# A change to a kernel

A Trainium2 kernel in raw Bass. Each change is traced through the code before it is run; then its result is given, and at the end why.

## The inputs

From the reference program:

~~~python
D_MODEL = 1024
BATCH = 1
SEQ = 256
DEPTH = 2
N_MIXERS = 2
D_FF = 2816
NORM_EPS = 1e-6
N_NORMS = 6
MACARON_WEIGHT = 0.5
GLA_HEADS = 4
GLA_DK = D_MODEL // 2
GLA_DV = D_MODEL
GLA_HK = GLA_DK // GLA_HEADS
GLA_HV = GLA_DV // GLA_HEADS
GLA_RANK = 16
GLA_GATE_NORMALIZER = 16.0
GLA_CHUNK = 64
GLA_IN = 2 * GLA_DK + 2 * GLA_DV + GLA_RANK
SSD_EXPAND = 2
SSD_DI = SSD_EXPAND * D_MODEL
SSD_HEADDIM = 64
SSD_HEADS = SSD_DI // SSD_HEADDIM
SSD_STATE = 128
SSD_GROUPS = 8
SSD_HPG = SSD_HEADS // SSD_GROUPS
SSD_CONV = 4
SSD_CHUNK = 64
SSD_CONV_DIM = SSD_DI + 2 * SSD_GROUPS * SSD_STATE
SSD_IN = SSD_DI + SSD_CONV_DIM + SSD_HEADS
kernel_name = 'hybrid_gla_ssd_macaron_sandwich'
_drawn_inputs = setup_inputs
def setup_inputs(seed: int = 0) -> dict:
    key = jax.random.key(seed)
    ks = jax.random.split(key, 20)
    f32 = jnp.float32
    n_gla = (DEPTH + 1) // 2
    n_ssd = DEPTH // 2
    def nrm(k, shape, scale):
        return jax.random.normal(k, shape, f32) * scale
    x = nrm(ks[0], (BATCH, SEQ, D_MODEL), 1.0)
    ffn_w_gate = nrm(ks[1], (DEPTH, 2, D_MODEL, D_FF), D_MODEL ** -0.5)
    ffn_w_up = nrm(ks[2], (DEPTH, 2, D_MODEL, D_FF), D_MODEL ** -0.5)
    ffn_w_down = nrm(ks[3], (DEPTH, 2, D_FF, D_MODEL), D_FF ** -0.5)
    norm_gain = 1.0 + nrm(ks[4], (DEPTH, N_NORMS, D_MODEL), 0.05)
    gla_w_in = nrm(ks[5], (n_gla, D_MODEL, GLA_IN), D_MODEL ** -0.5)
    gla_w_gk2 = nrm(ks[6], (n_gla, GLA_RANK, GLA_DK), GLA_RANK ** -0.5)
    gla_b_gk = nrm(ks[7], (n_gla, GLA_DK), 0.1)
    gla_norm = 1.0 + nrm(ks[8], (n_gla, GLA_DV), 0.05)
    gla_w_out = nrm(ks[9], (n_gla, GLA_DV, D_MODEL), GLA_DV ** -0.5)
    ssd_w_in = nrm(ks[10], (n_ssd, D_MODEL, SSD_IN), D_MODEL ** -0.5)
    ssd_conv_w = nrm(ks[11], (n_ssd, SSD_CONV, SSD_CONV_DIM), SSD_CONV ** -0.5)
    ssd_conv_b = nrm(ks[12], (n_ssd, SSD_CONV_DIM), 0.05)
    dt0 = jnp.exp(jax.random.uniform(ks[13], (n_ssd, SSD_HEADS), f32, math.log(1e-3), math.log(0.1)))
    ssd_dt_bias = dt0 + jnp.log(-jnp.expm1(-dt0))
    ssd_A_log = jnp.log(jax.random.uniform(ks[14], (n_ssd, SSD_HEADS), f32, 1.0, 16.0))
    ssd_D = 1.0 + nrm(ks[15], (n_ssd, SSD_HEADS), 0.1)
    ssd_norm = 1.0 + nrm(ks[16], (n_ssd, SSD_DI), 0.05)
    ssd_w_out = nrm(ks[17], (n_ssd, SSD_DI, D_MODEL), SSD_DI ** -0.5)
    return {'x': x, 'ffn_w_gate': ffn_w_gate, 'ffn_w_up': ffn_w_up, 'ffn_w_down': ffn_w_down,
            'norm_gain': norm_gain, 'gla_w_in': gla_w_in, 'gla_w_gk2': gla_w_gk2, 'gla_b_gk': gla_b_gk,
            'gla_norm': gla_norm, 'gla_w_out': gla_w_out, 'ssd_w_in': ssd_w_in, 'ssd_conv_w': ssd_conv_w,
            'ssd_conv_b': ssd_conv_b, 'ssd_dt_bias': ssd_dt_bias, 'ssd_A_log': ssd_A_log, 'ssd_D': ssd_D,
            'ssd_norm': ssd_norm, 'ssd_w_out': ssd_w_out}
def setup_inputs(seed=0):
    import zlib
    import numpy as np
    out = dict(_drawn_inputs(seed))
    spreads = {}
    factors = {}
    for name, (base, spread) in spreads.items():
        noise = np.random.default_rng([zlib.crc32(name.encode()), seed]).standard_normal(out[name].shape)
        drawn = base * np.exp(spread * noise) if base else spread * noise
        out[name] = __import__('jax').numpy.asarray(drawn.astype(out[name].dtype))
    for name, factor in factors.items():
        out[name] = (out[name] * factor).astype(out[name].dtype)
    return out
~~~

## The kernel

This version passes the check below. Parts that the changes do not touch are left out, as marked.

~~~python
from contextlib import ExitStack
import concourse.bass as bass
from concourse import mybir
ALU = mybir.AluOpType
ACT = mybir.ActivationFunctionType
F32 = mybir.dt.float32
F32R = mybir.dt.float32r
I32 = mybir.dt.int32
P = 128
T = 256
NT = T // P
D = 1024
# ... lines 13 to 16 left out
NF = D_FF // UW
EPS = 1e-6
CH = 64
HPG = 4
# ... lines 21 to 38 left out
PHASES = [("ffn", 0, 0), ("gla", 0, 0), ("ffn", 0, 1), ("ffn", 1, 0), ("ssd", 0, 0), ("ffn", 1, 1)]
# ... lines 40 to 44 left out
def out_unit(g, n, n0):
    if isinstance(g, int) and g == n - 1:
        return SLOT_P3, n + n0[SLOT_P3]
    return SLOT_O, g + n0[SLOT_O]
# ... lines 49 to 64 left out
def first_use(phase):
    ahead = {"ffn": (0, 0, 0, 0), "gla": (-1, -1, 0, 0), "ssd": (-1, -1, -1, 1)}[PHASES[phase][0]]
# ... lines 67 to 82 left out
class Links:
# ... lines 84 to 88 left out
    def start(self, ins):
        self.k += 1
        ins.then_inc(self.sem, 1)
# ... lines 92 to 94 left out
        self.before = self.base + self.k
# ... lines 96 to 99 left out
def trunk(nc, x, ffn_w_gate, ffn_w_up, ffn_w_down, norm_gain, gla_w_in, gla_w_gk2, gla_b_gk,
          gla_norm, gla_w_out, ssd_w_in, ssd_conv_w, ssd_conv_b, ssd_dt_bias, ssd_A_log, ssd_D,
          ssd_norm, ssd_w_out, out):
    with ExitStack() as ctx:
# ... lines 104 to 111 left out
        hT = sb("hT", [P, 2, 2, 2, T], F32R)
# ... lines 113 to 124 left out
        zs = sb("zs", [P, NT, 256])
        vs = sb("vs", [P, NT, 256])
        yn = sb("yn", [P, NT, 256])
# ... lines 128 to 149 left out
        ps = ctx.enter_context(nc.psum_tensor("ps", [P, 8, 512], F32))
# ... lines 151 to 161 left out
        NEG = DA
        A, B, C, E = 4, 5, 6, 7
        GG0, GS0, GB0 = 32, 40, 56
        loaded = [sem(f"loaded{s}") for s in range(4)]
        hi_done = [sem(f"hi_done{s}") for s in range(4)]
        lo_done = [sem(f"lo_done{s}") for s in range(4)]
# ... lines 168 to 200 left out
        y_done, y_sq, y_out, yn_done = sem("y_done"), sem("y_sq"), sem("y_out"), sem("yn_done")
        zs_done, zn_out = sem("zs_done"), sem("zn_out")
        yT_mm, yT_hi, yT_lo = sem("yT_mm"), sem("yT_hi"), sem("yT_lo")
# ... lines 204 to 208 left out
        def _(sp):
# ... lines 210 to 213 left out
            def load_cols(slot, w, col, count):
                dst = raw[:, slot, :].rearrange("p (k n) -> p k n", k=KD)
                src = cols(w, at(col))
                if count is not None:
                    sp.wait_ge(lo_done[slot], count)
# ... lines 219 to 221 left out
            def load_two(slot, w, col0, col1, count):
                dst = raw[:, slot, :].rearrange("p (k c n) -> p k c n", k=KD, c=2)
                starts = at(col0), at(col1)
                if count is not None:
                    sp.wait_ge(lo_done[slot], count)
                for c, col in enumerate(starts):
                    sp.dma_start(dst[:, :, c, :], cols(w, col, P)).then_inc(loaded[slot], 16)
            def load_rows(slot, w, row, count):
                dst = raw[:, slot, :].rearrange("p (j n) -> p j n", j=2)
                starts = at(row), at(row + P)
                if count is not None:
                    sp.wait_ge(lo_done[slot], count)
# ... lines 234 to 245 left out
            def load_first(ph, slot):
# ... lines 247 to 249 left out
                if kind == "ffn":
                    wg, wu = ffn_w_gate[layer, which], ffn_w_up[layer, which]
                    for s in range(2):
                        if used_before(ph, s):
                            sp.wait_ge(lo_done[s], used_before(ph, s))
# ... lines 255 to 418 left out
        def _(act):
            def hi(slot, count):
# ... lines 421 to 423 left out
                act.activation(ws[:, slot, 0, :], raw[:, slot, :], ACT.Copy).then_inc(hi_done[slot], 1)
            def hi_last(n, n0):
                act.wait_ge(loaded[SLOT_P3], (n + n0[SLOT_P3]) * 32)
                act.wait_ge(tile_mm[SLOT_P1], (n + n0[SLOT_P1]) * 2)
                act.activation(ws[:, SLOT_P1, 0, :], raw[:, SLOT_P3, :], ACT.Copy).then_inc(hi_done[SLOT_P3], 1)
            def hi_out_last(n, n0):
                act.wait_ge(loaded[SLOT_P3], (n + 1 + n0[SLOT_P3]) * 32)
                act.wait_ge(tile_mm[SLOT_P3], (n - 1 + n0[SLOT_P3]) * 2)
                act.activation(ws[:, SLOT_P3, 0, :], raw[:, SLOT_P3, :], ACT.Copy).then_inc(hi_done[SLOT_P3], 1)
            def tiles_out(slot, count, banks, outs, done, scales=(1.0, 1.0)):
                for c in range(2):
                    act.wait_ge(tile_mm[slot], count * 2 + c + 1)
                    act.activation(outs[c], ps[:, banks + c, 0:T], ACT.Copy, scale=scales[c]).then_inc(done, 1)
# ... lines 437 to 448 left out
            def post_root(b, t):
# ... lines 450 to 452 left out
                act.activation(ROOT[t], SS[t][1], ACT.Sqrt, scale=1.0 / (D * w ** 2), bias=E0[t]).then_inc(root_post, 1)
            def pre_root(b, t):
# ... lines 455 to 460 left out
                act.activation(ROOTP[t], SP[t], ACT.Sqrt, scale=1.0 / D, bias=EPS_COL[1.0]).then_inc(root_pre, 1)
            def x_high(b, t, ks):
                for k in ks:
                    act.wait_ge(xnT, 8 * b + 4 * t + k // 2 + 1)
                    act.activation(xT[:, k, 0, t * P:(t + 1) * P], ps[:, A + k // 2, (k % 2) * P:(k % 2 + 1) * P],
                                   ACT.Copy, scale=gcol[:, 16 * b + k:16 * b + k + 1]).then_inc(xT_hi, 1)
            def gate_up_hi(unit, q, first=None):
# ... lines 468 to 475 left out
                if first is not None:
                    for s in range(2):
                        if used_before(first, s):
                            act.wait_ge(tile_mm[s], 2 * used_before(first, s))
                c = slice(q * QW, (q + 1) * QW)
                act.activation(ws[:, 0:2, 0, c], raw[:, 0:2, c], ACT.Copy).then_inc(gu_hi, 1)
            def gate(unit, t, bank):
                act.wait_ge(gu_mm, unit * 2 + t + 1)
                act.activation(fm[:, t, :], ps[:, bank + t, 0:UW], ACT.Silu, scale=RPRE[t]).then_inc(silu_g, 1)
            def hT_high(unit, t, par):
                act.wait_ge(hT_mm, unit * 2 + t + 1)
                act.activation(hT[:, par, :, 0, t * P:(t + 1) * P], ps[:, C + t, 0:T].rearrange("p (j n) -> p j n", j=2),
                               ACT.Copy).then_inc(h_hi, 1)
            def boundary(b):
# ... lines 490 to 493 left out
                if b == 0:
                    act.wait_ge(gains_T, 1)
                    act.activation(gcol[:, :], ps[:, 3, 0:12 * KD], ACT.Copy).then_inc(gains_done, 1)
# ... lines 497 to 512 left out
                if mixed:
# ... lines 514 to 518 left out
                    act.activation(sw[:, :, 0, 0:SSD_H], dtw[:, :, :], ACT.Copy).then_inc(small_hi, 1)
# ... lines 520 to 531 left out
            def ffn(ph):
# ... lines 533 to 559 left out
                if ph == 0:
                    act.wait_ge(cols_T, 1)
                    act.activation(pcol[:, :, :].rearrange("p a n -> p (a n)"), ps[:, 2, 0:256], ACT.Copy).then_inc(cols_done, 1)
                    act.wait_ge(params_in, 16 * 11)
                    act.activation(sw[:, :, 0, 0:GLA_RANK], lrw[:, :, :], ACT.Copy).then_inc(small_hi, 1)
# ... lines 565 to 568 left out
                last = units + NF - 1
# ... lines 570 to 579 left out
            def gla_start(ph, n0):
                unit = gate_units_before(ph)
                def pair_out(t):
                    act.wait_ge(gu_mm, unit * 2 + t + 1)
                    act.wait_ge(r_done, NT * ph + t + 1)
                    act.activation(zf[:, t, :], ps[:, t, 0:UW], ACT.Copy, scale=RPRE[t]).then_inc(p2_out, 1)
                    act.wait_ge(r_squared, 1)
                    act.activation(vs[:, t, :], ps[:, t, UW:2 * UW], ACT.Copy, scale=R2[:, t:t + 1]).then_inc(p3_out, 1)
# ... lines 588 to 590 left out
                act.activation(lrT, ps[0:GLA_RANK, C, 0:T], ACT.Copy).then_inc(small_out, 1)
# ... lines 592 to 612 left out
            def decays(g, heads=range(HPG)):
                act.wait_ge(cs_causal, g + 1)
                for h in heads:
                    for t in range(NT):
                        cols = exps[:, bass.ds(g * GROUP_COLS + (h * T + t * P), P)]
                        ins = act.activation(cols, cols, ACT.Exp, bias=dtv[:, NEG, t, bass.ds(g * HPG + h, 1)])
                if heads[-1] == HPG - 1:
                    ins.then_inc(decay_done, 1)
            def ssd_start(ph, n0):
                unit = gate_units_before(ph)
                def pair_out(t):
                    act.wait_ge(gu_mm, unit * 2 + t + 1)
                    act.activation(zf[:, t, :], ps[:, t, 0:UW], ACT.Copy).then_inc(p3_out, 1)
                    act.activation(zn[:, t, :], ps[:, t, UW:2 * UW], ACT.Copy).then_inc(zn_out, 1)
                def feature_out(slot, count, c, out, done):
                    act.wait_ge(tile_mm[slot], count * 2 + c + 1)
                    act.activation(out, ps[:, A + c, 0:T], ACT.Copy).then_inc(done, 1)
                act.wait_ge(small_mm, 2)
                act.activation(dtT, ps[0:SSD_H, 2, 0:T], ACT.Copy).then_inc(small_out, 1)
# ... lines 632 to 639 left out
                act.activation(csT, ps[0:SSD_H, E, 0:T], ACT.Copy).then_inc(cs_copied, 1)
# ... lines 641 to 655 left out
            def mixer(ph, kind, n):
# ... lines 657 to 660 left out
                def body(g, proj, scan, outp):
                    if not scan and not outp:
                        return
                    first = isinstance(g, int) and g == 1
                    paired_first = first and not ssd
                    ahead = isinstance(g, int) and g == n - 1
                    tail = scan and not proj
                    def gate_silu():
                        if not first:
                            if ssd:
                                act.wait_ge(y_done, g - 1)
                            else:
                                act.wait_ge(y_out, 2 * (g - 1 + G))
                        act.wait_ge(p3_out if ssd else p2_out, 2 * (g - 1 + G) + 2)
                        act.activation(zs[:, :, :], zf[:, :, :], ACT.Silu).then_inc(zs_done, 1)
                    def feature(o, c):
                        act.wait_ge(conv_step, 16 * o + (16 if c > 1 else 8))
# ... lines 678 to 685 stand in the diff
                        act.wait_ge(tile_mm[SLOT_P3], (o + n0[SLOT_P3]) * 2 + t + 1)
                        act.activation((zf if ssd else vs)[:, t, :], ps[:, bank, 0:T], ACT.Copy,
                                       scale=1.0 if ssd else R2[:, t:t + 1]).then_inc(p3_out, 1)
                    def y_root():
# ... lines 690 to 693 left out
                    if scan and not tail and not (ssd and first):
                        gate_silu()
                    if proj:
                        if not ssd:
                            act.wait_ge(feat_done, 4 * (g + G))
                        tiles_out(SLOT_P1, g + n0[SLOT_P1], A,
                                  [feat[:, c, CONV - 1:] if ssd else ca[:, c, :] for c in range(2)], p1_out)
                    def transposed(bank):
# ... lines 702 to 708 stand in the diff
                    if scan:
                        act.wait_ge(tok_T, g - 1 + G + 1)
                        if ssd:
                            if not first:
                                act.wait_ge(tok_mul, 4 * (g - 1))
                            act.activation(xtok[:, :, :].rearrange("p t n -> p (t n)"), ps[:, E, :],
                                           ACT.Copy).then_inc(tok_out, 1)
                        else:
                            act.activation(xw[:, 0, 0:P], ps[:, E, 0:P], ACT.Copy).then_inc(tok_out, 1)
                    if proj and not (first and ssd):
                        if first:
                            act.wait_ge(zs_done, 1)
                        elif ahead:
# ... lines 722 to 724 left out
                        if ssd and isinstance(g, int) and g == 2:
# ... lines 726 to 728 left out
                        tiles_out(SLOT_P2, g + n0[SLOT_P2], 0 if first else A,
                                  [feat[:, 2 + c, CONV - 1:] if ssd else zf[:, c, :] for c in range(2)], p2_out,
                                  (1.0, 1.0) if ssd else RPRE)
                    if scan and ssd:
                        act.wait_ge(e_mm, g - 1 + G + 1)
                        act.activation(bcb[:, :], ps[:, B if tail else C, 0:384], ACT.Copy).then_inc(e_out, 1)
                    if first and ssd:
                        hi(SLOT_P1, g + n0[SLOT_P1] + 1)
                        gate_silu()
                        act.wait_ge(zs_done, G + 1)
                        act.activation(zf[:, :, :], zn[:, :, :], ACT.Copy).then_inc(p3_out, 2)
                        decays(g)
                        tiles_out(SLOT_P2, g + n0[SLOT_P2], 0, [feat[:, 2 + c, CONV - 1:] for c in range(2)], p2_out)
                        act.wait_ge(y_done, g)
                        squares()
# ... lines 744 to 746 left out
                        hi(*out_unit(g - 1, n, n0))
                        return
                    if ahead and not ssd:
                        act.wait_ge(p2_out, 2 * (g + G) + 2)
                        act.activation(xtok, zf[:, :, :], ACT.Silu).then_inc(zs_done, 1)
                        act.activation(DUMMY, EPS_COL[1.0], ACT.Sqrt)
                        hi_out_last(n, n0)
                    if tail:
# ... lines 755 to 757 left out
                        transposed(C)
# ... lines 759 to 763 left out
                    elif proj and not ahead:
                        hi(SLOT_P1, g + n0[SLOT_P1] + 1)
                        hi(SLOT_P2, g + n0[SLOT_P2] + 1)
                    if ssd and proj:
                        decays(g)
                    if proj and ssd:
                        for c in range(2):
                            feature(g, c)
                    if proj and scan and not paired_first:
                        hi(*out_unit(g - 1, n, n0))
                    if proj and ssd:
                        feature(g, 2)
                    if scan:
                        act.wait_ge(off_mm, g - 1 + G + 1)
                    if proj and ssd:
                        feature(g, 3)
                    if ahead and ssd:
                        act.activation(DUMMY, EPS_COL[1.0], ACT.Sqrt)
# ... lines 782 to 788 stand in the diff
                        for q in range(0 if ssd else 1, 2):
                            gate_up_hi(gate_units_before(ph + 1), q, ph + 1)
                    if not scan:
                        for q in range(2, NQ):
                            gate_up_hi(gate_units_before(ph + 1), q, ph + 1)
                    if ahead:
                        p3_tile(g, 0, C)
                    elif proj:
                        tiles_out(SLOT_P3, g + n0[SLOT_P3], 2 if paired_first else C,
                                  [(zf if ssd else vs)[:, t, :] for t in range(2)], p3_out,
                                  (1.0, 1.0) if ssd else [R2[:, t:t + 1] for t in range(2)])
                    if paired_first:
                        hi(*out_unit(g - 1, n, n0))
# ... lines 802 to 817 left out
        def _(dve):
            step = Links(dve, dve_step)
            def lo(slot, count):
                dve.wait_ge(hi_done[slot], count + 1)
                low_part(slot, slice(0, UNIT)).then_inc(lo_done[slot], 1)
            def lo_last(count):
# ... lines 824 to 829 stand in the diff
            def rsqrt2(ss, width):
                m, y, a, mh = (sm[:, o:o + 2] for o in (16, 18, 20, 22))
                step(dve.tensor_scalar(m, ss, 1.0 / width, EPS, ALU.mult, ALU.add))
                step.start(dve.tensor_scalar(mh, m, -0.5, None, ALU.mult))
                step(dve.tensor_scalar(y.bitcast(I32), m.bitcast(I32), 1, None, ALU.logical_shift_right))
                step(dve.tensor_scalar(y.bitcast(I32), y.bitcast(I32), -1.0, MAGIC, ALU.mult, ALU.add))
                for _ in range(3):
                    for o, wait in ((0, step.start), (1, step)):
                        c = slice(o, o + 1)
# ... lines 839 to 842 left out
            def newton(y, mh, a, last):
                step(dve.scalar_tensor_tensor(out=a, in0=y, scalar=mh, in1=y, op0=ALU.mult, op1=ALU.mult))
                last(dve.scalar_tensor_tensor(out=y, in0=a, scalar=1.5, in1=y, op0=ALU.add, op1=ALU.mult))
            def gained(b, t, n):
# ... lines 847 to 850 left out
                c = slice(n * 512, (n + 1) * 512)
                dve.tensor_tensor(GAINED[t][:, c], ps[:, 2 * t + n, :], gpost[:, c], ALU.mult).then_inc(post_read, 1)
                if n == 0:
                    step.start(dve.tensor_scalar(ME0[t], SS[t][0], -0.5 / (D * w ** 2), -0.5 * EPS / w ** 2, ALU.mult, ALU.add))
            def post_root(b, t):
# ... lines 856 to 858 left out
                step.start(dve.tensor_scalar(MH[t], SS[t][1], -0.5 / (D * w ** 2), ME0[t], ALU.mult, ALU.add))
# ... lines 860 to 862 left out
            def x_update(b, t, n):
                c = slice(n * 512, (n + 1) * 512)
# ... lines 865 to 867 left out
            def pre_root(b, t):
                dve.wait_ge(sq_pre, NT * b + t + 1)
                step.start(dve.tensor_scalar(MHP[t], SP[t], -0.5 / D, -0.5 * EPS, ALU.mult, ALU.add))
                dve.wait_ge(root_pre, NT * b + t + 1)
                step(dve.reciprocal(RPRE[t], ROOTP[t]))
                newton(RPRE[t], MHP[t], TMPP[t], lambda ins: ins.then_inc(r_done, 1))
            def x_scaled(b, t):
                dve.wait_ge(r_done, NT * b + t + 1)
                for n in range(2):
                    c = slice(n * 512, (n + 1) * 512)
# ... lines 878 to 888 left out
            def gate_up_lo(unit, q):
                dve.wait_ge(gu_hi, unit * 4 + (q + 1))
                c = slice(q * QW, (q + 1) * QW)
                dve.tensor_tensor(ws[:, 0:2, 1, c], raw[:, 0:2, c], ws[:, 0:2, 0, c].bitcast(F32),
                                  ALU.subtract).then_inc(gu_lo, 1)
            def hidden(unit, t, bank):
                dve.wait_ge(silu_g, unit * 2 + t + 1)
                dve.scalar_tensor_tensor(out=fm[:, 2 + t, :], in0=ps[:, bank + t, UW:2 * UW], scalar=RPRE[t], in1=fm[:, t, :],
                                         op0=ALU.mult, op1=ALU.mult).then_inc(h_done, 1)
            def hT_low(unit, t, par):
                dve.wait_ge(h_hi, unit * 2 + t + 1)
                cs = slice(t * P, (t + 1) * P)
                dve.tensor_tensor(hT[:, par, :, 1, cs], ps[:, C + t, 0:T].rearrange("p (j n) -> p j n", j=2),
                                  hT[:, par, :, 0, cs].bitcast(F32), ALU.subtract).then_inc(hT_ready, 1)
# ... lines 903 to 955 left out
            def ffn(ph):
# ... lines 957 to 991 left out
                last = units + NF - 1
# ... lines 993 to 1002 left out
            def gla_start(ph, n0):
# ... lines 1004 to 1009 left out
                dve.tensor_tensor(lrT, lrT, ps[0:GLA_RANK, E, 0:T], ALU.mult).then_inc(lr_scaled, 1)
# ... lines 1011 to 1038 left out
            def decayed(g, count, which):
                dve.wait_ge(p1_out, count + 2)
                def part(o, to, of, n):
                    return dve.scalar_tensor_tensor(out=fm[:, o, to:to + n], in0=ca[:, o % 2, of:of + n],
                                                    scalar=1.0 if o % 2 else P ** -0.5,
                                                    in1=exps[:, bass.ds(g * T + (o * 1024 + of), n)],
                                                    op0=ALU.mult, op1=ALU.mult)
                for o in which:
                    if o < 2:
                        part(o, 0, 0, T).then_inc(feat_done, 1)
# ... lines 1049 to 1055 left out
            def convolution(g, c0):
                for k in range(CONV):
                    for j in range(2):
                        c = c0 + j
                        tile = 2 * g + c if c < 2 else g + 8 * c
                        src, tap = feat[:, c, k:k + T], pcol[:, 0, bass.ds(tile + 32 * k, 1)]
                        if k == 0:
                            ins = dve.tensor_scalar(ca[:, c, :], src, tap, None, ALU.mult)
                        else:
                            dve.wait_ge(conv_step, 16 * g + (4 * c0 + 2 * k + j - 1))
                            ins = dve.scalar_tensor_tensor(out=ca[:, c, :], in0=src, scalar=tap, in1=ca[:, c, :],
                                                           op0=ALU.mult, op1=ALU.add)
                        ins.then_inc(conv_step, 1)
            def ssd_start(ph, n0):
# ... lines 1070 to 1092 left out
                step(dve.tensor_copy(dtv[:, CS:CSL + 1, :, :].rearrange("p a t h -> p (a t h)")[:, 0:96], ps[:, C, 0:96]))
# ... lines 1094 to 1104 left out
            def mixer(ph, kind, n):
# ... lines 1106 to 1113 left out
                def norm(g, rooted):
# ... lines 1115 to 1129 left out
                        if not ssd:
                            step(dve.tensor_tensor(sm[:, 24:26], ss, R2, ALU.mult))
                            ss = sm[:, 24:26]
                        y = rsqrt2(ss, 256)
# ... lines 1134 to 1140 stand in the diff
                        dve.tensor_scalar(yn[:, t, :], yn[:, t, :], y[:, t:t + 1], 16.0 if rooted else None, ALU.mult,
                                          *((ALU.mult,) if rooted else ())).then_inc(yn_done, 1)
                def body(g, proj, scan, outp):
                    if not scan and not outp:
                        return
                    first = isinstance(g, int) and g == 1
                    paired_first = first and not ssd
                    ahead = isinstance(g, int) and g == n - 1
                    tail = scan and not proj
                    c0 = g * 2 + 2 * G
# ... lines 1151 to 1158 stand in the diff
                    if outp and (proj or not scan):
                        transposed(C)
                    if ssd and isinstance(g, int) and g == 2:
                        lo(*out_unit(0, n, n0))
                    if proj and not (first and ssd):
# ... lines 1164 to 1167 left out
                        if ahead:
# ... lines 1169 to 1174 left out
                    if scan:
                        if ssd:
# ... lines 1177 to 1184 left out
                            if ahead:
# ... lines 1186 to 1188 left out
                            if tail:
                                transposed(C)
                        else:
                            dve.wait_ge(e_mm, g - 1 + G + 1)
                            scores = ps[:, B if tail else C, 0:2 * P].rearrange("p (t i) -> p t i", t=2)
# ... lines 1194 to 1197 left out
                    if tail and not ssd:
                        lo(*out_unit(n - 2, n, n0))
                        state_copied()
                        transposed(C)
                    if ahead and not ssd:
                        decayed(g, c0, (1, 3, 0))
                    if proj and not ahead and not paired_first:
                        lo(SLOT_P1, g + n0[SLOT_P1] + 1)
                    if scan and not ssd and not tail:
                        state_copied()
                    if ahead and not ssd:
                        lo(*out_unit(n - 1, n, n0))
                    if paired_first:
                        lo(SLOT_P1, g + n0[SLOT_P1] + 1)
                    if proj:
                        if ssd and not ahead and not first:
                            dve.wait_ge(p2_out, c0 + 2)
                            convolution(g, 2)
                        elif not ssd and not ahead:
                            decayed(g, c0, (1, 3, 0))
                    if scan:
                        if not first:
                            dve.wait_ge(yT_mm, g - 1 + G)
                        if ssd:
                            dve.wait_ge(tok_mul, 4 * g)
                            dve.wait_ge(in_mm, g)
# ... lines 1224 to 1236 stand in the diff
                                dve.wait_ge(y_sq, 2 * (g - 1 + G) + t + 1)
                                dve.tensor_tensor(yn[:, t, :], ps[:, A + t, 0:256], (xtok if tail else zs)[:, t, :],
                                                  ALU.mult).then_inc(y_out, 1)
                            if proj:
                                decayed(g, c0, (2,))
                    if first and ssd:
                        dve.wait_ge(p1_out, c0 + 2)
                        dve.wait_ge(feat_done, 4 * (g + G))
                        convolution(g, 0)
# ... lines 1246 to 1255 stand in the diff
                    if scan and proj and not ahead and not (ssd and first):
                        lo(*out_unit(g - 1, n, n0))
                    if not scan:
# ... lines 1259 to 1289 left out
        def _(pe):
            def gate_up(k, t, bank):
                for a, b in ((0, 0), (0, 1), (1, 0)):
                    mm = pe.matmul(ps[:, bank + t, :].rearrange("p (s n) -> p s n", s=2), xT[:, k, a, t * P:(t + 1) * P],
# ... lines 1294 to 1296 left out
            def hidden_T(unit, t):
                pe.wait_ge(h_done, unit * 2 + t + 1)
                if not (isinstance(unit, int) and unit == 0):
                    pe.wait_ge(hT_ready, unit * 2 + t - 1)
# ... lines 1301 to 1308 stand in the diff
                                       start=(first and j + a + b == 0), stop=(last and j == 1 and a == 1),
                                       skip_group_check=True)
                if n == 1:
                    mm.then_inc(tile_mm[slot], 1)
                elif last:
                    mm.then_inc(y_half, 1)
# ... lines 1315 to 1331 left out
            def feature_tiles(slot, banks, columns=(0, 1), free=None):
                for c in columns:
                    if free is not None:
                        pe.wait_ge(free[0], free[1] + c + 1)
                    for k in range(KD):
                        off = k * UW + c * P
                        for a, b in ((0, 0), (0, 1), (1, 0)):
                            mm = pe.matmul(ps[:, banks + c, 0:T], ws[:, slot, a, off:off + P], xT[:, k, b, :],
# ... lines 1340 to 1342 left out
            def token_tiles(slot, banks, tiles=(0, 1), home=None):
                for t in tiles:
                    for k in range(KD):
                        for a, b in ((0, 0), (0, 1), (1, 0)):
                            mm = pe.matmul(ps[:, banks + t, 0:UW], xT[:, k, a, t * P:(t + 1) * P],
                                           ws[:, slot if home is None else home, b, k * UW:(k + 1) * UW],
# ... lines 1349 to 1356 left out
            def split(slot, count):
                pe.wait_ge(lo_done[slot], count + 1)
            def first_pair(ph, between=None):
                units = gate_units_before(ph)
                order = [(t, k) for t in range(NT) for k in range(KD)] if ph else [(t, k) for k in range(KD) for t in range(NT)]
                for t, k in order:
# ... lines 1363 to 1372 left out
                    if between is not None and (t, k) == (1, KD // 2 - 1):
                        between()
            def ffn(ph):
                units, hiddens = gate_units_before(ph), hidden_before(ph)
                n0 = first_use(ph)
                def sweep(u):
                    unit = u + units
                    for k in range(KD):
                        if k % 2 == 0:
                            pe.wait_ge(gu_lo, unit * 4 + (k // 2 + 1))
                        for t in range(NT):
                            if k == 0 and not (isinstance(u, int) and u == 1):
# ... lines 1385 to 1390 left out
                        if isinstance(u, int) and u == 1 and k == 3:
                            for t in range(NT):
                                hidden_T(hiddens, t)
                def down_ready(unit, t, slot, count):
                    pe.wait_ge(lo_done[slot], count + 1)
                    pe.wait_ge(hT_ready, unit * 2 + t + 1)
                def body(u, slot, count, par, first=False):
                    sweep(u)
                    for t in range(NT):
                        down_ready(u + (hiddens - 1), t, slot, count)
                        if first and ph == 0 and t == 1:
                            pe.wait_ge(cols_done, 1)
                        for n in range(2):
                            down_half(slot, par, t, n, first)
# ... lines 1405 to 1417 left out
                last = hiddens + NF - 1
# ... lines 1419 to 1429 left out
                down_half(odd[0], 1, 1, 0)
                down_half(odd[0], 1, 1, 1)
                down_ready(last, 1, *even)
                down_half(even[0], 0, 1, 0, last=True)
                if unscaled(ph + 1):
                    x_transposed(ph + 1, 0)
                down_half(even[0], 0, 1, 1, last=True)
            def small(width, ph, bank, ready):
                for k in range(KD):
                    pe.wait_ge(xT_lo, 16 * ph + 8 + (k + 1 if ready is None else ready))
                    for a, b in ((0, 0), (0, 1), (1, 0)):
                        mm = pe.matmul(ps[0:width, bank, 0:T], sw[:, k, a, 0:width], xT[:, k, b, :],
# ... lines 1442 to 1444 left out
            def gla_start(ph, n0):
                def low_rank():
                    pe.wait_ge(small_lo, 1)
                    small(GLA_RANK, ph, C, KD)
# ... lines 1449 to 1455 left out
                for h in range(GLA_H):
                    mm = pe.matmul(ps[:, C + h // 2, (h % 2) * T:(h % 2 + 1) * T], wgk[:, h * P:(h + 1) * P], lrT,
# ... lines 1458 to 1462 left out
            def ssd_start(ph, n0):
# ... lines 1464 to 1501 left out
                for o, lhs, t in ((0, tri[:, :], 0), (32, tri[:, :], 1), (64, ones[:, :], 0)):
                    mm = pe.matmul(ps[:, C, o:o + 32], lhs, dtv[:, DA, t, :], start=True, stop=True, skip_group_check=True)
# ... lines 1504 to 1509 left out
            def mixer(ph, kind, n):
# ... lines 1511 to 1513 left out
                def body(g, proj, scan, outp):
                    if not scan and not outp:
                        return
                    first = isinstance(g, int) and g == 1
                    paired_first = first and not ssd
                    last = not proj and not scan
                    ahead = isinstance(g, int) and g == n - 1
                    tail = scan and not proj
                    c0 = g * 2 + 2 * G
                    if proj:
                        split(SLOT_P1, g + n0[SLOT_P1])
                        if scan and not first:
                            pe.wait_ge(y_out, c0 - 2)
                        if scan:
# ... lines 1528 to 1538 stand in the diff
                        if ssd:
                            for t in range(NT):
                                for j in range(2):
                                    to = (2 * t + j) * P
# ... lines 1543 to 1546 left out
                    def scores(o, bank):
                        pe.wait_ge(feat_done, 4 * (o + G) + 4)
                        if ssd:
                            pe.transpose(ps[:, bank, 0:P], fm[:, 2, 0:P], ident[:, :])
                            for t in range(NT):
                                i = slice(t * P, (t + 1) * P)
                                mm = pe.matmul(ps[:, bank, P + t * P:2 * P + t * P], fm[:, 2, i], fm[:, 3, i], start=True,
                                               stop=True, skip_group_check=True)
                        else:
                            for c in range(4):
                                i, r = slice(c * CH, (c + 1) * CH), slice((c % 2) * CH, (c % 2 + 1) * CH)
                                mm = pe.matmul(ps[r, bank, c * CH:(c + 1) * CH], fm[:, 1, i], fm[:, 0, i], start=True, stop=True,
                                               skip_group_check=True)
                            for to, keys, queries in ((CH, 3, 1), (3 * CH, 2, 0)):
                                mm = pe.matmul(ps[0:CH, bank, to:to + CH], fm[:, 3, keys * CH:(keys + 1) * CH],
                                               fm[:, 2, queries * CH:(queries + 1) * CH], start=True, stop=True,
                                               skip_group_check=True)
                        mm.then_inc(e_mm, 1)
# ... lines 1565 to 1581 stand in the diff
                        transpose_rows(C)
                    if paired_first:
                        split(SLOT_P2, g + n0[SLOT_P2])
                        pe.wait_ge(p2_out, 2)
                        pe.wait_ge(p3_out, 2)
                        token_tiles(SLOT_P2, 0)
                    if scan and proj:
# ... lines 1589 to 1591 left out
                    if proj and not first:
# ... lines 1593 to 1598 left out
                    if scan and proj:
                        if outp:
                            pe.wait_ge(yT_lo, 2 * (g - 2 + G) + 2)
                        scores(g - 1, C)
                    if first and ssd:
# ... lines 1604 to 1607 left out
                    if outp and proj:
                        add_output(g - 2)
                    elif last:
                        add_output(n - 1, (0,), True)
                        add_output(n - 1, (1,), True)
                    if tail:
                        pe.wait_ge(p3_out, 2 * (g - 1 + G) + 1)
                        transpose_rows(C)
                    if scan:
# ... lines 1617 to 1623 left out
                        if proj and not first:
# ... lines 1625 to 1637 left out
                        if tail:
                            pe.wait_ge(p3_out, 2 * (g - 1 + G) + 2)
                        if ssd:
# ... lines 1641 to 1647 left out
                            pe.matmul(ps[:, B, 0:256], fm[:, 3, P:2 * P], st[:, 0, :], start=True, stop=True,
                                      skip_group_check=True).then_inc(off_mm, 1)
                        else:
# ... lines 1651 to 1654 left out
                            pe.matmul(ps[:, B, 0:256], fm[:, 2, P:2 * P], st[:, 0, :], start=False, stop=True,
                                      skip_group_check=True).then_inc(off_mm, 1)
                    if tail:
                        add_output(n - 2)
                    if ahead:
                        split(SLOT_P3, g + n0[SLOT_P3])
                        pe.wait_ge(state_done, G + g if ssd else g)
                        token_tiles(SLOT_P3, C, (0,), SLOT_P1)
# ... lines 1663 to 1665 left out
                        scores(g, B)
# ... lines 1667 to 1669 left out
                    elif first:
# ... lines 1671 to 1674 left out
                    elif proj:
                        split(SLOT_P3, g + n0[SLOT_P3])
                        if scan:
# ... lines 1678 to 1720 left out
~~~

## The check

Each version is built for the chip and then run in the instruction-level simulator with its race detector on. The run must end, and the outputs must be finite and agree with the reference within bounds. A version can fail by a data race, a semaphore race, a deadlock, NaN or inf, wrong values, a read of memory that it has not written, or a refusal by the build. The simulator fills memory that was never written with NaN and refuses most reads of bytes that still belong to an earlier tile. The race detector takes semaphore waits and drains, with what follows from them, as order. Queue order serves between TensorE's matmuls and transposes, except in the row-tile case below; on another engine it does not order a compute instruction's write after an earlier compute instruction's read, whatever the distance. It also counts as data races, when nothing orders them, two engines on one PSUM bank and 32-partition quadrant, reads included; two matmuls from different row tiles of one tiling mode into one bank and quadrant; and two Pool instructions in which different Q7 cores both read or both write the same 16 partitions, the cores being counted from each operand's start partition. A wait on an engine's compute instruction covers its earlier compute instructions. Most reads of SBUF or PSUM bytes last written under another tensor's name are refused, padding included.

## Change 1, to the kernel above

~~~diff
--- before.py
+++ after.py
@@ -678,8 +678,10 @@
                         tile = 2 * o + c if c < 2 else o + 8 * c
                         act.activation(fm[:, c, :], ca[:, c, :], ACT.Silu,
                                        bias=pcol[:, 1, bass.ds(tile, 1)]).then_inc(feat_done, 1)
-                    def squares():
+                    def squares(by_tile=False):
                         for t in range(NT):
+                            if by_tile and t == 1:
+                                act.wait_ge(y_done, g + 1)
                             act.activation(JUNK[:, t * 256:(t + 1) * 256], yn[:, t, :] if ssd else ps[:, A + t, 0:256],
                                            ACT.Square, accum_out=sm[:, 8 + t:9 + t]).then_inc(y_sq, 1)
                     def p3_tile(o, t, bank):
@@ -702,7 +704,7 @@
                         act.wait_ge(yT_mm, g - 2 + G + 1)
                         par = 0 if scan else 1
                         for j in range(2):
-                            act.activation(hT[:, par, j, 0, :], ps[:, bank, j * T:(j + 1) * T], ACT.Copy,
+                            act.activation(hT[:, par, j, 0, :], ps[:, bank if scan or j == 0 else B, j * T:(j + 1) * T], ACT.Copy,
                                            scale=pcol[:, 1, bass.ds(2 * g + (gain0 - 4 + j), 1)]).then_inc(yT_hi, 1)
                     if outp and (proj or not scan):
                         transposed(C)
@@ -782,7 +784,7 @@
                     if scan:
                         if ssd:
                             act.wait_ge(y_done, g)
-                        squares()
+                        squares(tail and ssd)
                     if ahead or tail:
                         y_root()
                     if tail:
@@ -824,6 +826,12 @@
                 dve.wait_ge(hi_done[SLOT_P3], count + 1)
                 dve.tensor_tensor(ws[:, SLOT_P1, 1, :], raw[:, SLOT_P3, :], ws[:, SLOT_P1, 0, :].bitcast(F32),
                                   ALU.subtract).then_inc(lo_done[SLOT_P3], 1)
+            def lo_half(slot, count, h):
+                dve.wait_ge(hi_done[slot], count + 1)
+                c = slice(h * D, (h + 1) * D)
+                ins = low_part(slot, c)
+                if h == 1:
+                    ins.then_inc(lo_done[slot], 1)
             def low_part(slot, cols):
                 return dve.tensor_tensor(ws[:, slot, 1, cols], raw[:, slot, cols], ws[:, slot, 0, cols].bitcast(F32),
                                          ALU.subtract)
@@ -1134,7 +1142,7 @@
                     if not ssd:
                         step(dve.tensor_tensor(y, y, R, ALU.mult))
                     if ssd:
-                        dve.wait_ge(y_done, g)
+                        dve.wait_ge(y_done, g + 1 if isinstance(g, int) and g == n else g)
                     else:
                         dve.wait_ge(y_out, 2 * (g - 1 + G) + 2)
                     for t in range(NT):
@@ -1151,8 +1159,9 @@
                     def transposed(bank):
                         par = 0 if scan else 1
                         for j in range(2):
-                            dve.wait_ge(yT_hi, 2 * (g - 2 + G) + 2)
-                            dve.scalar_tensor_tensor(out=hT[:, par, j, 1, :], in0=ps[:, bank, j * T:(j + 1) * T],
+                            dve.wait_ge(yT_hi, 2 * (g - 2 + G) + (2 if scan else j + 1))
+                            dve.scalar_tensor_tensor(out=hT[:, par, j, 1, :],
+                                                     in0=ps[:, bank if scan or j == 0 else B, j * T:(j + 1) * T],
                                                      scalar=pcol[:, 1, bass.ds(2 * g + (gain0 - 4 + j), 1)],
                                                      in1=hT[:, par, j, 0, :].bitcast(F32), op0=ALU.mult,
                                                      op1=ALU.subtract).then_inc(yT_lo, 1)
@@ -1224,13 +1233,20 @@
                             y_all = yn[:, :, :].rearrange("p t n -> p (t n)")
                             hs = bass.ds((g - 1) * HPG, HPG)
                             step(dve.tensor_tensor(y_all, ps[:, A, :], dx[:, :, :].rearrange("p t n -> p (t n)"), ALU.add))
+                            if tail:
+                                dve.wait_ge(zs_done, g - 1 + G + 1)
+                                dve.tensor_tensor(yn[:, 0, :], yn[:, 0, :], zs[:, 0, :], ALU.mult).then_inc(y_done, 1)
                             dve.wait_ge(off_mm, g - 1 + G + 1)
                             dve.tensor_tensor(by_head(vs[:, 1, :]), by_head(ps[:, B, 0:256]), heads(dtv[:, CDEC, 1, hs]),
                                               ALU.mult).then_inc(y_out, 2)
                             dve.wait_ge(y_out, 2 * (g - 1 + G) + 2)
                             step(dve.tensor_tensor(yn[:, 1, :], yn[:, 1, :], vs[:, 1, :], ALU.add))
                             dve.wait_ge(zs_done, g - 1 + G + 1)
-                            dve.tensor_tensor(y_all, y_all, zs[:, :, :].rearrange("p t n -> p (t n)"), ALU.mult).then_inc(y_done, 1)
+                            if tail:
+                                dve.tensor_tensor(yn[:, 1, :], yn[:, 1, :], zs[:, 1, :], ALU.mult).then_inc(y_done, 1)
+                            else:
+                                dve.tensor_tensor(y_all, y_all, zs[:, :, :].rearrange("p t n -> p (t n)"),
+                                                  ALU.mult).then_inc(y_done, 1)
                         else:
                             dve.wait_ge(zs_done, g - 1 + G + 1)
                             for t in range(NT):
@@ -1246,10 +1262,14 @@
                         norm(g, tail)
                     if proj and not ahead:
                         lo(SLOT_P2, g + n0[SLOT_P2] + 1)
-                    if ssd and scan and not first and (ahead or tail):
+                    if ssd and ahead:
                         lo(*out_unit(g - 1, n, n0))
+                    if ssd and tail:
+                        lo_half(*out_unit(n - 1, n, n0), 0)
                     if scan and not (first and ssd):
                         norm(g, ahead or tail)
+                    if ssd and tail:
+                        lo_half(*out_unit(n - 1, n, n0), 1)
                     if first and ssd:
                         dve.wait_ge(p2_out, c0 + 2)
                         convolution(g, 2)
@@ -1301,8 +1321,10 @@
                 for j in range(2):
                     mm = pe.transpose(ps[:, C + t, j * P:(j + 1) * P], fm[:, 2 + t, j * P:(j + 1) * P], ident[:, :])
                 mm.then_inc(hT_mm, 1)
-            def down_half(slot, par, t, n, first=False, last=False):
+            def down_half(slot, par, t, n, first=False, last=False, second=None):
                 for j in range(2):
+                    if j == 1 and second is not None:
+                        pe.wait_ge(yT_lo, second)
                     for a, b in ((0, 0), (0, 1), (1, 0)):
                         off = j * D + n * 512
                         mm = pe.matmul(ps[:, 2 * t + n, :], hT[:, par, j, a, t * P:(t + 1) * P], ws[:, slot, b, off:off + 512],
@@ -1528,11 +1550,12 @@
                             feature_tiles(SLOT_P1, A, (0, 1), (p2_out, c0 - 2))
                         else:
                             feature_tiles(SLOT_P1, A)
-                    def transpose_rows(bank, o=g - 2):
-                        pe.wait_ge(yn_done, 2 * (o + G) + 2)
-                        for j in range(2):
-                            for t in range(NT):
-                                mm = pe.transpose(ps[:, bank, j * T + t * P:j * T + (t + 1) * P],
+                    def transpose_rows(bank, o=g - 2, other=None):
+                        second = bank if other is None else other
+                        for t in range(NT):
+                            pe.wait_ge(yn_done, 2 * (o + G) + t + 1)
+                            for j in range(2):
+                                mm = pe.transpose(ps[:, bank if j == 0 else second, j * T + t * P:j * T + (t + 1) * P],
                                                   yn[:, t, j * P:(j + 1) * P], ident[:, :])
                         mm.then_inc(yT_mm, 1)
                     def rows(o):
@@ -1565,17 +1588,19 @@
                     def add_output(o, tiles=(0, 1), last=False):
                         slot, count = out_unit(o, n, n0)
                         split(slot, count)
-                        pe.wait_ge(yT_lo, 2 * (o + G) + 2)
+                        rows_ready = 2 * (o + G) + 2
+                        by_half = tail or last
+                        pe.wait_ge(yT_lo, rows_ready - 1 if by_half else rows_ready)
                         par = 1 if isinstance(o, int) and o == n - 1 else 0
                         opens = not ssd and o == 0
                         if opens:
                             pe.wait_ge(p3_out, 4)
                         for t in tiles:
-                            down_half(slot, par, t, 0, first=opens, last=last)
+                            down_half(slot, par, t, 0, opens, last, rows_ready if by_half and t == 0 else None)
                             if last and t == 1:
                                 x_transposed(ph + 1, 0)
                             if tail and t == 1:
-                                transpose_rows(C, n - 1)
+                                transpose_rows(C, n - 1, B)
                             down_half(slot, par, t, 1, first=opens, last=last)
                     if outp and proj:
                         pe.wait_ge(p3_out, c0)
~~~

### Trace

1. Hunks in order.
 - ACT `squares(by_tile)`: an extra `y_done` wait of g+1 before tile 1.
 - ACT `transposed`: j=1 reads bank B instead of C when `scan` is false.
 - The ACT call becomes `squares(tail and ssd)`.
 - DVE `lo_half`: the low part in two halves of D columns, with `lo_done` on h=1.
 - DVE `norm`: `y_done` wait n+1 when g == n.
 - DVE `transposed`: `yT_hi` threshold j+1 and bank B for j=1 when not scan.
 - DVE SSD scan: in the tail, the multiply by zs is split by tile, giving two `y_done` increments.
 - DVE order: `lo` in ahead; in the tail, half 0 before `norm` and half 1 after it.
 - PE `down_half(second)`: a `yT_lo` wait before j=1.
 - PE `transpose_rows`: t outside, one `yn_done` wait per tile, optional second bank.
 - PE `add_output`: half waits in tail and last; the transposes of n-1 go to C and B.

2. `y_done` counts. SSD has 2048/256 = 8 groups, so n = 8 is taken. Bodies g=1..7 add one each: after g=1 it is 1, after g=4 it is 4, after g=7 it is 7. Tail g=8 adds one after yn tile 0 (8) and one after tile 1 (9). ACT waits `y_done >= g` = 8, squares tile 0, then waits 9 before tile 1. `norm(8)` waits 9. `gate_silu` asks for g-1, at most 7. In `PHASES` the SSD phase occurs once and GLA uses `y_out`, so no later trip inherits the extra count among the printed lines. Any `y_done` wait in an omitted line is not judged.

3. Is tile 0 final when `y_done` reaches 8? `step(dve.tensor_tensor(y_all, ps[:, A, :], ...))` goes through `Links`, whose wait is in lines left out; the adjacent chain `step(... yn[:, 1, :] ...)` relies on the same object. The multiply then writes only `yn[:, 0, :]`, and the later add and multiply write only `yn[:, 1, :]`. ACT reading tile 0 while DVE works on tile 1 touches disjoint bytes. The zs operand is covered by the new `dve.wait_ge(zs_done, g - 1 + G + 1)` placed ahead of it.

4. Can that earlier `zs_done` wait deadlock? It now precedes `off_mm` on DVE. The silu comes from ACT, which needs `y_done` 7 and `p3_out`. ACT waits `y_done` 8 only at squares, after the silu had to be issued in the old order too. PE's `off_mm` needed nothing from DVE after the y_all add, since DVE used to wait for it at that same place. Lines 759-763, which probably hold the silu of the tail, are left out. Both waits had to be met before the old multiply, and no printed producer of either waits on `y_out` or `y_done` of the tail, so swapping the two closes no cycle.

5. Same-engine hazards in `norm`. It rewrites `yn[:, t, :]` in place after `y_done >= 9`. That covers tile 1's multiply and, as an earlier instruction of the engine, tile 0's. ACT's squares read both tiles; the norm uses their accumulators, so it follows `y_sq` (the wait is in omitted lines 1115-1129, unchanged). Does the earlier tile-0 square overwrite sm[:, 8] while it is still needed? Its last reader on DVE is the norm of g=7, earlier there than the `y_done` 8 increment.

6. `lo_half`: D = 1024 and the unit is 8*256 = 2048 columns, so halves 0:1024 and 1024:2048 cover it. In the tail g-1 = n-1, so slot and count are those of the old `lo`. `lo_done` rises once, on half 1, and a wait on it covers the earlier half. Each half has `hi_done` count+1. Ahead (g=7) keeps its full `lo` for unit 6. `not first` vanished from the condition, but first and ahead cannot coincide with n=8. `low_part` is defined later in the enclosing function, yet called only in bodies.

7. Does moving half 1 after `norm` block anything? `norm` needs ACT's squares and root. PE in the tail calls `add_output(n - 2)`, which splits on SLOT_O, raised in ahead; only the following body needs the P3 count. SP's reload of P3 is merely later, and ACT's `gate_up_hi` stands after `y_root`. No circle results.

8. `transpose_rows` in a middle trip, g=4, o=2: tile 0 waits 2*(2+G)+1, tile 1 waits +2. Could bank C be written too early, after one norm increment instead of two? The norm's two increments are adjacent in one loop on DVE with no other engine's event between, and every earlier C reader on DVE precedes the first. ACT's copies out of C are held by `p3_out` c0, printed before the call. yn tile 1 is still being scaled in SBUF while PE reads only tile 0. `yT_mm` rises after all four transposes.

9. Tail `transpose_rows(C, n - 1, B)`. Who last read bank 5? SSD: ACT's `bcb` copy and DVE's `vs[:, 1, :]` product; DVE waits its own `y_out`, and ACT's copy precedes its squares. The first `yn_done` follows both. GLA: tile 1's result sits in A+1 = B, read by ACT's square and DVE's y product; `norm` waits `y_out` 2*(g-1+G)+2, and DVE waited for each `y_sq` before that product. Both reads are ordered. Bank C: in the tail DVE and ACT read it for group n-2; PE passed `yT_lo` rows_ready inside `down_half` for t=0 before reaching the transposes at t==1.

10. Last body, g=n+1. PE wrote j=0 to C 0:256 and j=1 to B 256:512, and the readers use the same `j * T` columns in the same banks. ACT waits `yT_mm` n+G, reads C, raises `yT_hi`, then reads B. DVE at +1 reads C while ACT reads B: two banks, no conflict. DVE at +2 reads B after ACT has finished there. By the Trainium skill's page on PSUM, a collision is per bank and quadrant, reads included, so the bank split is what makes the reduced wait sound. In the tail scan is true, both j stay in C and the threshold remains +2.

11. Half waits on PE. Tail: rows_ready-1 means hT[:, 0, 0] has its low part, and the high part precedes it. The second wait stands before j=1 for t=0, n=0; all later `down_half` calls follow in queue order. In the last body the first call uses tiles (0,), so the second wait happens there; the call with (1,) waits rows_ready-1 only, but PE has already passed rows_ready. Middle bodies keep the full wait. While PE multiplies j=0 into bank 0, DVE reads B and writes hT[:, 1, 1]: disjoint.

12. `x_transposed(ph + 1, 0)` fills banks from A on, B included, as `x_high` shows. It is issued at t == 1 of the last call, after rows_ready, so DVE's read of B is over and ACT's with it. The hT par=1 writes come after the old FFN readers, as before. The positional call `opens, last, ...` matches first, last, second. A wait in the middle of an accumulation changes no start flag.

13. Weighing: no fault followed from the printed lines. The riskiest new access is the j=1 transpose into bank B, closed by `yn_done` following `y_out` and `y_sq`, and by the rows_ready wait before `x_transposed`. The remaining risk lies in omitted waits around the tail silu. The forecast is a pass.

Verdict before the run: it passes the check (chance of passing: 84 in 100).

### Result

The version passed the check. It also gave the right result on a Trainium2 chip.

## Why change 1 passed

A near version failed with a data race:

~~~text
PsumBankConflict: PSUM bank conflict (core 0): DVE READ(ps) and the earlier Activation READ(ps) both use PSUM bank 6, partitions 0-31, and nothing orders them: the earlier instruction is Activation instruction #227 and engine DVE is only synchronized with Activation instructions through #226.
Prior Instruction I-1199 : ACT Activation out=[dt.float32r@hT_set+512:[[2048, 128], [1, 256]]] in=[dt.float32@ps_set+3328:[[4096, 128], [1, 256]], 0, dt.float32@pcol_set+165:[[256, 128], [1, 1]], 0] func=ActivationFunctionType.Copy  update:S[yT_hi]++1
[cut]
~~~

From that version to this one:

~~~diff
--- before.py
+++ after.py
@@ -705,5 +705,5 @@
                         par = 0 if scan else 1
                         for j in range(2):
-                            act.activation(hT[:, par, j, 0, :], ps[:, bank, j * T:(j + 1) * T], ACT.Copy,
+                            act.activation(hT[:, par, j, 0, :], ps[:, bank if scan or j == 0 else B, j * T:(j + 1) * T], ACT.Copy,
                                            scale=pcol[:, 1, bass.ds(2 * g + (gain0 - 4 + j), 1)]).then_inc(yT_hi, 1)
                     if outp and (proj or not scan):
@@ -1160,6 +1160,7 @@
                         par = 0 if scan else 1
                         for j in range(2):
-                            dve.wait_ge(yT_hi, 2 * (g - 2 + G) + (2 if proj else j + 1))
-                            dve.scalar_tensor_tensor(out=hT[:, par, j, 1, :], in0=ps[:, bank, j * T:(j + 1) * T],
+                            dve.wait_ge(yT_hi, 2 * (g - 2 + G) + (2 if scan else j + 1))
+                            dve.scalar_tensor_tensor(out=hT[:, par, j, 1, :],
+                                                     in0=ps[:, bank if scan or j == 0 else B, j * T:(j + 1) * T],
                                                      scalar=pcol[:, 1, bass.ds(2 * g + (gain0 - 4 + j), 1)],
                                                      in1=hT[:, par, j, 0, :].bitcast(F32), op0=ALU.mult,
@@ -1550,9 +1551,10 @@
                         else:
                             feature_tiles(SLOT_P1, A)
-                    def transpose_rows(bank, o=g - 2):
+                    def transpose_rows(bank, o=g - 2, other=None):
+                        second = bank if other is None else other
                         for t in range(NT):
                             pe.wait_ge(yn_done, 2 * (o + G) + t + 1)
                             for j in range(2):
-                                mm = pe.transpose(ps[:, bank, j * T + t * P:j * T + (t + 1) * P],
+                                mm = pe.transpose(ps[:, bank if j == 0 else second, j * T + t * P:j * T + (t + 1) * P],
                                                   yn[:, t, j * P:(j + 1) * P], ident[:, :])
                         mm.then_inc(yT_mm, 1)
@@ -1599,5 +1601,5 @@
                                 x_transposed(ph + 1, 0)
                             if tail and t == 1:
-                                transpose_rows(C, n - 1)
+                                transpose_rows(C, n - 1, B)
                             down_half(slot, par, t, 1, first=opens, last=last)
                     if outp and proj:
~~~

A high-part copy on ACT and a low-part read on DVE can meet in one PSUM bank. DVE may start j=0 once ACT's j=0 copy is done, while ACT is still copying j=1.

The near version waited `(2 if proj else j + 1)`, so the tail body also took the early count, with both j in bank C = 6. The message fits the tail. `ps_set+3328` is 6·512 + 256, the j=1 half of C. `hT_set+512` is par 0, which needs `scan`. `pcol_set+165` leaves column 37 after 128, which GG0 = 32 gives at g = 4, j = 1: the GLA tail. The access on the DVE side is not printed; the j=0 read is likely, as DVE was synchronised only through #226.

This version waits `(2 if scan else j + 1)`, so the tail waits for both copies. The last body keeps j+1, but `other=B`, passed as `transpose_rows(C, n - 1, B)`, puts j=1 in bank 5, and both readers use `bank if scan or j == 0 else B`. There DVE reads C while ACT reads B. The near version's last body, with both j in C, had the same exposure (not run on its own).

The deciding rule, two engines on one bank and quadrant with reads included, stands in the message and in the Trainium skill's PSUM page.

The trace in hindsight. Step 10 decided it: it separates the last body (two banks, threshold j+1) from the tail (both j in C, threshold +2), the very place where the near version broke. Steps 9, 11 and 12 close the other sides of bank B and the half waits. 

Step 3 leaned on the `Links` wait, step 4 on the left-out tail silu and the left-out waits before `off_mm`, and step 5 on the left-out `y_sq` wait. The pass settles these doubts for the simulator, and the chip run gave the right result.

To carry over. When a wait is lowered so that one engine starts on the first half while another still reads the second, check for every body that takes the lower count that the halves lie in different PSUM banks. Two reads in one bank and quadrant already collide.
